# A change to a kernel

A Trainium2 kernel in Tile. Each change is traced through the code before it is run; then its result is given, and at the end why.

## The inputs

From the reference program:

~~~python
D_MODEL = 1024
BATCH = 1
SEQ = 256
DEPTH = 2
CTX_LEN = 256
GRID_W = 64
DA_HEADS = 6
DA_DIM = 32
DA_VDIM = 2 * DA_DIM
MLA_HEADS = 6
MLA_NOPE = 64
MLA_ROPE = 32
MLA_VDIM = 64
MLA_Q_RANK = 256
MLA_KV_RANK = 128
RET_HEADS = 4
RET_DIM = 64
RET_CHUNK = 128
DA_WIDTH = DA_HEADS * DA_VDIM
MLA_WIDTH = MLA_HEADS * MLA_VDIM
RET_WIDTH = RET_HEADS * RET_DIM
MIX_WIDTH = DA_WIDTH + MLA_WIDTH + RET_WIDTH
IN_SPLIT_SIZES = (DA_HEADS * 2 * DA_DIM, DA_HEADS * 2 * DA_DIM, DA_HEADS * DA_VDIM,
                  MLA_Q_RANK, MLA_KV_RANK, MLA_ROPE,
                  RET_WIDTH, RET_WIDTH, RET_WIDTH, RET_WIDTH)
IN_COLS = sum(IN_SPLIT_SIZES)
ATTN_ROT_DIM = 32
ROPE_BASE = 10000.0
Q_BLOCK = 128
N_EXPERTS = 16
N_GROUPS = 4
EXPERTS_PER_GROUP = N_EXPERTS // N_GROUPS
TOPK_GROUP = 1
TOP_K = 2
D_EXPERT = 512
ROUTED_SCALE = 1.0
N_MOD = 6
ALPHA = (2 * DEPTH) ** 0.25
BETA = (8 * DEPTH) ** -0.25
LN_EPS = 1e-5
RMS_EPS = 1e-6
~~~

The reference program's inputs, by name, type and shape:

~~~text
x: float32 [1, 256, 1024]
c: float32 [1, 1024]
ctx: float32 [1, 256, 1024]
c_ctx: float32 [1024]
w_ada: float32 [2, 1024, 6144]
b_ada: float32 [2, 6144]
w_in: float32 [2, 1024, 2592]
da_lambda: float32 [2, 4, 32]
da_subln: float32 [2, 64]
mla_q_norm: float32 [2, 256]
mla_w_uq: float32 [2, 256, 576]
mla_kv_norm: float32 [2, 128]
mla_w_ukv: float32 [2, 128, 768]
ret_decay_f: float32 [2, 4]
ret_decay_b: float32 [2, 4]
w_out: float32 [2, 1024, 1024]
ln1_g: float32 [2, 1024]
ln1_b: float32 [2, 1024]
router_w: float32 [1024, 16]
router_b: float32 [16]
exp_w1: float32 [2, 16, 1024, 512]
exp_w3: float32 [2, 16, 1024, 512]
exp_w2: float32 [2, 16, 512, 1024]
ln2_g: float32 [2, 1024]
ln2_b: float32 [2, 1024]
~~~

## The kernel

This version passes the check below. Parts that the changes do not touch are left out, as marked.

~~~python
import math
from contextlib import ExitStack
import numpy as np
import concourse.bass as bass
import concourse.tile as tile
from concourse import mybir
F32 = mybir.dt.float32
F32R = mybir.dt.float32r
BF = mybir.dt.bfloat16
I32 = mybir.dt.int32
AF = mybir.ActivationFunctionType
ALU = mybir.AluOpType
AX = mybir.AxisListType
# ... lines 14 to 17 left out
LN_EPS = 1e-5
# ... lines 19 to 21 left out
BIG = 8192.0
# ... lines 23 to 89 left out
    slots = np.array([s for plan in PLANS for s in sum(plan, [])])
# ... lines 91 to 95 left out
class Stream:
# ... lines 97 to 100 left out
        self.tiles = {}
# ... lines 102 to 104 left out
    def add_ring(self, pool, bufs, tag, limit, halves=False, most=None):
        self.rings.append({"pool": pool, "free": bufs, "bufs": bufs, "tag": tag, "limit": limit, "halves": halves})
        self.pump(most)
    def drop_ring(self):
        r = self.rings.pop()
        assert r["free"] == r["bufs"], (r["free"], r["bufs"])
# ... lines 111 to 137 left out
    def take(self):
# ... lines 139 to 159 left out
def build(tc, x_in, ctx_in, wada, win, wout, wexp, wqkv, rw, prm_in, bro_in, lnr, cst_in, out, dbg=None):
# ... lines 161 to 163 left out
    V, A = Engine(nc.vector, load, "V"), Engine(nc.scalar, load, "A")
    G, T, S = nc.gpsimd, nc.tensor, nc.sync
# ... lines 166 to 179 left out
        for _, w in CHUNKS:
# ... lines 181 to 195 left out
    def want_exp(l):
        def part(t, lo, hi):
            ss = slots_of(l, t)
# ... lines 199 to 230 left out
    ws = Stream(nc, aps, widths)
    ws.known = marks["known", 0]
    cp = es.enter_context(tc.tile_pool(name="cp", bufs=1))
    ring = es.enter_context(tc.tile_pool(name="ring", bufs=1))
    hlp = es.enter_context(tc.tile_pool(name="hlp", bufs=4))
# ... lines 236 to 245 left out
    def C(name):
        o, n = CST[name]
        return cst[:, o:o + n]
# ... lines 249 to 254 left out
    ident = C("ident")
    eps_l = cp.tile([128, 1], F32, name="eps_l")
# ... lines 257 to 259 left out
    mean_of = cp.tile([128, 1], F32, name="mean_of")
    V.memset(mean_of, 1.0 / 1024)
    tab = cp.tile([128, 1], F32, name="tab")
# ... lines 263 to 265 left out
    def copy(out, in_, eng=None):
        if eng is None:
            n = int(np.prod(out.shape[1:]))
            eng = "A" if load["A"] + n / 1.2 + 170 < load["V"] + n / 0.96 + 70 else "V"
        if eng == "A":
            A.copy(out, in_)
        else:
            V.tensor_copy(out, in_)
    def level():
        load["A"] = load["V"] = 0.0
    def acc():
        return ps.tile([128, 512], F32, tag="acc", name="acc", bufs=2)
    def tpb():
        return ps.tile([128, 512], F32, tag="tp", name="tp", bufs=2)
    def sbig():
        return ps.tile([128, 1024], F32, tag="s", name="s", bufs=2)
# ... lines 282 to 288 left out
        T.matmul(o, lhsT=lh, rhs=rh, start=start, stop=False, skip_group_check=True)
        T.matmul(o, lhsT=lh, rhs=rl, start=False, stop=False, skip_group_check=True)
        T.matmul(o, lhsT=ll, rhs=rh, start=False, stop=stop, skip_group_check=True)
# ... lines 292 to 312 left out
        A.activation(t1, t1, AF.Exp, scale=-1.0)
        V.tensor_scalar_add(t2, t1, 1.0)
        A.activation(t3, t2, AF.Ln)
        V.tensor_scalar(ueq, t2, 1.0, None, op0=ALU.is_equal)
# ... lines 317 to 374 left out
        tp = tpb()
# ... lines 376 to 394 left out
        nc.scalar.dma_start(dst, bass.AP(tensor=src.tensor, offset=src.offset, ap=[[0, 128], [1, 1024]]))
    def spread(dst, src, q0, scale=1.0):
# ... lines 397 to 408 left out
    def lnrow(dst, which, l, queue=None):
        src = lnr[which, l]
        (queue or nc.scalar).dma_start(dst, bass.AP(tensor=src.tensor, offset=src.offset, ap=[[0, 128], [1, 1024]]))
    class Norm:
        def __init__(self, pool, n, bufs=2):
            self.st = pool.tile([128, n, 2, 6], F32, tag="bst", name="bst", bufs=bufs)
            self.mv = pool.tile([128, n, 2], F32, tag="bmv", name="bmv", bufs=bufs)
# ... lines 416 to 419 left out
        def finish(self, shift):
            mv, rs = self.mv, self.rs
# ... lines 422 to 446 left out
            h = p.tile([128, 8, w], F32R, tag="A", name=nm + "H")
# ... lines 448 to 478 left out
    def attention(l, mx, at, hH, hL, mix):
        last = l == DEPTH - 1
        NT = 2 if last else 4
        W = NT * 128
        tiles = range(NT)
# ... lines 484 to 523 left out
        ss = at.tile([128, 2, 4], F32, name="ss")
# ... lines 525 to 556 left out
        kT = mx.tile([96, 6, 512], F32, tag="A", name="kT")
# ... lines 558 to 632 left out
        sums = at.tile([128, NT, 16], F32, name="sums")
# ... lines 634 to 636 left out
        def mean_square(b):
            sq = at.tile([128, 512], F32, tag="w5", name="sq", bufs=3)
# ... lines 639 to 684 left out
                KK = [hlp.tile([128, 2, 512], F32R, tag="wh", name="KK") for _ in range(2)]
                QF = [hlp.tile([128, 2, 512], F32R, tag="wl", name="QF") for _ in range(2)]
# ... lines 687 to 755 left out
        dx = hlp.tile([128, 2, 512], F32, tag="wh", name="dx")
# ... lines 757 to 766 left out
        for d_, (lp, lgx, tab, pc) in enumerate(((lpf, lgf, "cp1", "rp"), (lpb, lgb, "cm", "p"))):
# ... lines 768 to 774 left out
        for dst, src, c0 in ((rkT, zkv, 0), (rqT, zqg, 0), (gT, zqg, 256)):
# ... lines 776 to 801 left out
        stt = hlp.tile([128, 1024], F32, tag="wl", name="ST")
# ... lines 803 to 888 left out
    def second_norm(l):
        xT, x2 = x1t["T"][:, 0], x1t["t"]
        for k in range(8):
            V.tensor_scalar(xT[:, k], xT[:, k], gains("ln2g", l)[:, k:k + 1], gains("ln2b", l)[:, k:k + 1], op0=ALU.mult,
                            op1=ALU.add)
        for i in range(2):
            for n in range(2):
                tp = tpb()
                for k in range(4):
                    T.transpose(tp[:, 128 * k:128 * k + 128], xT[:, 4 * n + k, 128 * i:128 * i + 128], ident)
                copy(x2[:, i, 512 * n:512 * n + 512], tp)
    mixer = Mix(0)
    at_stack = ExitStack()
    at = at_stack.enter_context(tc.tile_pool(name="at0", bufs=1, side="right"))
    xs = []
    for i in range(4):
        t = at.tile([128, 1024], F32, tag="P" if i < 3 else "AT", name="xs", bufs=3 if i < 3 else 2)
        nc.scalar.dma_start(t, (x_in if i < 2 else ctx_in)[128 * (i % 2):128 * (i % 2) + 128, :])
        xs.append(t)
# ... lines 908 to 915 left out
    for l in range(DEPTH):
        last = l == DEPTH - 1
        NT = 2 if last else 4
        W = NT * 128
        tiles = range(NT)
        ns = 1 if last else 2
        if l:
            at_stack = ExitStack()
            at = at_stack.enter_context(tc.tile_pool(name=f"at{l}", bufs=1, side="right"))
# ... lines 925 to 929 left out
        def wout_half(pool, tags):
            for half in range(2):
                raw = ws.take()
                for q in range(2):
                    pieces.append(split(raw[:, 1024 * q:1024 * q + 1024], 1024, pool, tags))
                ws.done()
        wout_half(None, ("wh", "wl"))
        by_time = (0, 1, 2, 6, 7, 3, 4, 5)
        for b in by_time:
            copy(mH[:, b, :], mix[:, b, :])
# ... lines 940 to 946 left out
        lnp = lns.enter_context(tc.tile_pool(name=f"lnp{l}", bufs=1))
# ... lines 948 to 954 left out
        wo = wos.enter_context(tc.tile_pool(name=f"wo{l}", bufs=4, side="right"))
        wout_half(wo, ("oh", "ol"))
        rowt = []
        for s in range(ns):
            for a in range(3):
                t = lnp.tile([128, 1024], F32, name=f"row{a}{s}")
                row(t, l, a, s)
                rowt.append(t)
        rws = lnp.tile([128, ns, 8, 32], F32, name="rws")
        csum = lnp.tile([128, ns, 32], F32, name="csum")
        tp = tpb()
        for s in range(ns):
            for a in range(2):
                G.tensor_tensor(rws[:, s, :, 16 * a:16 * a + 16], rwt, rt_of[l][:, 1 + a, s].unsqueeze(2).to_broadcast([128, 8, 16]),
                                op=ALU.mult)
            for k in range(8):
                T.matmul(tp[:, 32 * s:32 * s + 32], lhsT=one.to_broadcast([128, 128]), rhs=rws[:, s, k],
                         start=(k == 0), stop=(k == 7), skip_group_check=True)
        V.tensor_copy(csum.rearrange("p s c -> p (s c)"), tp[:, :32 * ns])
        lgt = acc()
        lgs = lnp.tile([128, NT, 16], F32, name="lgs")
        rbs = ExitStack()
        for i in tiles:
            st = i // 2
            m2r, gpr, bpr = rowt[3 * st:3 * st + 3]
# ... lines 980 to 982 left out
            xT = lnp.tile([128, 8, 128], F32, tag="xT", name="xT", bufs=2)
            halves = [slice(512 * n, 512 * n + 512) for n in range(2)]
            os_ = []
            for n in range(2):
                o = acc() if n else sbig()[:, 0:512]
                os_.append(o)
# ... lines 989 to 993 left out
            if i == NT - 1:
# ... lines 995 to 1003 left out
                ws.rings[0]["limit"] = marks[l]
                ws.add_ring(ringb, RB[l][0], "w", marks[l], most=None if last else 2)
                if last:
                    ws.add_ring(hlp, 4, ("wh", "wl"), marks[l], True)
            for n, c in enumerate(halves):
                tn = lnp.tile([128, 512], F32, tag="tn", name="tn", bufs=3)
                V.tensor_mul(tn, os_[n], m2r[:, c])
                V.scalar_tensor_tensor(xn[:, c], xn[:, c], ALPHA, tn, op0=ALU.mult, op1=ALU.add)
                tp = tpb()
                for k in range(4):
                    T.transpose(tp[:, 128 * k:128 * k + 128], xn[:, 512 * n + 128 * k:512 * n + 128 * k + 128], ident)
                A.copy(xT[:, 4 * n:4 * n + 4, :], tp.rearrange("p (k t) -> p k t", t=128))
                for k in range(4 * n, 4 * n + 4):
                    T.matmul(lgt[:, 16 * i:16 * i + 16], lhsT=xT[:, k, :], rhs=rws[:, st, k, 0:16], start=(k == 0),
                             stop=(k == 7), skip_group_check=True)
                nrm.half(0, n, xn[:, c])
            mean, rs, shift = nrm.finish(True)[0]
            lg_ = lgs[:, i]
            V.scalar_tensor_tensor(lg_, csum[:, st, 0:16], mean, lgt[:, 16 * i:16 * i + 16], op0=ALU.mult, op1=ALU.subtract)
            V.tensor_scalar(lg_, lg_, rs, -1.0, op0=ALU.mult, op1=ALU.mult)
            V.tensor_tensor(lg_, lg_, csum[:, st, 16:32], op=ALU.add)
            if i == NT - 1:
                A.activation(tab, rs, AF.Sigmoid)
            A.activation(xn, xn, AF.Identity, bias=shift, scale=rs)
            for c, eng in zip(halves, (V, G)):
                eng.tensor_tensor(h2[:, c], xn[:, c], gpr[:, c], op=ALU.mult)
                eng.tensor_tensor(h2[:, c], h2[:, c], bpr[:, c], op=ALU.add)
            if not last:
                nc.scalar.dma_start(h2d[128 * i:128 * i + 128, :], h2)
                if i == NT - 1:
                    ws.pump(after=h2[:, 1023:1024])
        rp_ = rbs.enter_context(tc.tile_pool(name=f"rt{l}", bufs=1, side="right"))
        def small(name, shape, dt=F32):
            return rp_.tile([128] + shape, dt, name=name)
        scr = small("scr", [NT, 16])
        A.activation(scr, lgs, AF.Sigmoid)
        if not last:
            xT = x1t["T"]
            ab = lnp.tile([128, 2, 8], F32, name="ab")
            for a, g in enumerate(("ln1g", "ln1b")):
                V.tensor_scalar_mul(ab[:, a], gains(g, l), ALPHA)
            for k in range(8):
                tp = tpb() if k % 2 else sbig()[:, 0:512]
                for i in tiles:
                    T.transpose(tp[:, 128 * i:128 * i + 128], x1[:, i, 128 * k:128 * k + 128], ident)
                A.activation(xT[:, :, k], tp.rearrange("p (s t) -> p s t", s=2), AF.Identity, bias=ab[:, 1, k:k + 1],
                             scale=ab[:, 0, k:k + 1])
        lns.close()
        ring2 = hps.enter_context(tc.tile_pool(name=f"ringc{l}", bufs=1))
        ws.add_ring(ring2, RB[l][1], "w", marks[l], most=None if last else 0)
        cho = small("cho", [NT, 16])
        V.tensor_tensor(cho, scr, B("rb")[:, None, :].to_broadcast([128, NT, 16]), op=ALU.add)
# ... lines 1056 to 1066 left out
        V.tensor_tensor(g2, g2, g3, op=ALU.max)
# ... lines 1068 to 1070 left out
        def first_max(v, desc, n, outm):
            V.reduce_max(r1, v, axis=AX.X)
            V.tensor_tensor(outm, v, r1.unsqueeze(2).to_broadcast([128, NT, n]), op=ALU.is_equal)
            V.tensor_tensor(outm, outm, desc[:, None, :].to_broadcast([128, NT, n]), op=ALU.mult)
            V.reduce_max(r1, outm, axis=AX.X)
            V.tensor_tensor(outm, outm, r1.unsqueeze(2).to_broadcast([128, NT, n]), op=ALU.is_equal)
        gm = small("gm", [NT, 4])
        first_max(gsv, C("gdesc"), 4, gm)
        cm = small("cm", [NT, 16])
        cmv = cm.rearrange("p i (g e) -> p (i g) e", e=4)
        gb = gm.rearrange("p i g -> p (i g)").unsqueeze(2).to_broadcast([128, NT * 4, 4])
        V.tensor_tensor(cmv, cho.rearrange("p i (g e) -> p (i g) e", e=4), gb, op=ALU.mult)
        gneg = small("gneg", [NT * 4])
        V.tensor_scalar(gneg, gm.rearrange("p i g -> p (i g)"), 1e30, -1e30, op0=ALU.mult, op1=ALU.add)
        V.tensor_tensor(cmv, cmv, gneg.unsqueeze(2).to_broadcast([128, NT * 4, 4]), op=ALU.add)
        o1 = small("o1", [NT, 16])
        o2 = small("o2", [NT, 16])
        first_max(cm, C("edesc"), 16, o1)
        V.scalar_tensor_tensor(cm, o1, -2e30, cm, op0=ALU.mult, op1=ALU.add)
        first_max(cm, C("edesc"), 16, o2)
# ... lines 1091 to 1094 left out
        pp = acc()
        for i in tiles:
            T.matmul(pp[:, 16 * i:16 * i + 16], lhsT=tri_b, rhs=seb[:, i, :], start=True, stop=(i == 0),
                     skip_group_check=True)
            for j in range(i):
                T.matmul(pp[:, 16 * i:16 * i + 16], lhsT=ones_b, rhs=seb[:, j, :], start=False, stop=(j == i - 1),
                         skip_group_check=True)
        for j in tiles:
            T.matmul(pp[:, 16 * NT:16 * NT + 16], lhsT=ones_b, rhs=seb[:, j, :], start=(j == 0), stop=(j == NT - 1))
        per_expert = small("pos1", [NT, 16])
        V.scalar_tensor_tensor(per_expert, pp[:, :16 * NT].rearrange("p (i e) -> p i e", e=16), 1.0, se, op0=ALU.add,
                               op1=ALU.mult)
        def CL(name):
            return C(name)[:, 16 * l:16 * l + 16]
        def on_tiles(pos, p):
            n = pos.shape[2]
            def bc(name):
                return CL(name)[:, None, 0:n].to_broadcast([128, NT, n])
# ... lines 1113 to 1115 left out
            V.scalar_tensor_tensor(pos, p, -1.0, t, op0=ALU.add, op1=ALU.add)
# ... lines 1117 to 1119 left out
        V.scalar_tensor_tensor(key, pp[:, 16 * NT:16 * NT + 16], 16.0, C("keya"), op0=ALU.mult, op1=ALU.add)
# ... lines 1121 to 1124 left out
        V.tensor_tensor(s256, key.unsqueeze(1).to_broadcast(bc3), key.unsqueeze(2).to_broadcast(bc3), op=ALU.is_gt)
        V.reduce_sum(rank, s256, axis=AX.X)
        V.tensor_tensor(slot_of, rank.unsqueeze(1).to_broadcast(bc3), CL("srank").unsqueeze(2).to_broadcast(bc3),
                        op=ALU.is_equal)
        def by_slot(dst, src):
            V.tensor_tensor(s256, slot_of, src.unsqueeze(1).to_broadcast(bc3), op=ALU.mult)
            V.reduce_sum(dst, s256, axis=AX.X)
        eid = small("eid", [16])
        eidi = small("eidi", [16], I32)
        by_slot(eid, C("eidx"))
        V.tensor_copy(eidi, eid)
        _, regs = nc.values_load_multi_w_load_instructions(
            eidi[0:1, 0:16], engines=[mybir.EngineType.SP], min_val=0, max_val=NE - 1,
            skip_runtime_bounds_check_because="the numbers of the sixteen experts")
        slot_expert.update({(l, s): r for s, r in enumerate(regs)})
        ws.known = marks[l]
        if last:
            ws.pump()
        pos1 = small("pos1s", [NT, 16])
        posm = small("posm", [NT, 16])
        for i in tiles:
            by_slot(pos1[:, i], per_expert[:, i])
        on_tiles(posm, pos1)
        exs = ExitStack()
        ex = exs.enter_context(tc.tile_pool(name=f"ex{l}", bufs=1))
        NM = 2 if last else 3
        VX = small("VX", [NM, 16])
        gt = small("gt", [NT, 16])
        def gates_of():
            V.tensor_mul(gt, scr, se)
            den = small("den", [NT])
            V.reduce_sum(den, gt, axis=AX.X)
            V.reciprocal(den, den)
            V.tensor_tensor(gt, gt, den.unsqueeze(2).to_broadcast([128, NT, 16]), op=ALU.mult)
        def tiles_beyond():
            nxf = small("nxf", [1])
            V.reduce_sum(nxf, VX.rearrange("p m e -> p (m e)"), axis=AX.X)
            nxi = small("nxi", [1], I32)
            V.tensor_copy(nxi, nxf)
            return nc.values_load(nxi[0:1, 0:1], min_val=0, max_val=16 * NM,
                                  skip_runtime_bounds_check_because="at most so many tiles for each expert")
        def next_beyond():
            wx = small("xw", [NM, 16])
            V.tensor_tensor(wx, VX, C("xdesc")[:, :16 * NM].rearrange("p (m e) -> p m e", e=16), op=ALU.mult)
            xr = small("xr", [1])
            wxf = wx.rearrange("p m e -> p (m e)")
            V.reduce_max(xr, wxf, axis=AX.X)
            V.tensor_scalar(wxf, wxf, xr, None, op0=ALU.is_equal)
            V.tensor_sub(VX, VX, wx)
            eo = small("eo", [16])
            V.reduce_sum(eo, wx.rearrange("p m e -> p e m"), axis=AX.X)
            xs_ = small("xs", [16])
            xb = small("xb", [1])
            V.reduce_sum(xs_[:, :NM], wx, axis=AX.X)
            V.tensor_mul(xs_[:, :NM], xs_[:, :NM], C("iota")[:, 1:NM + 1])
            V.reduce_sum(xb, xs_[:, :NM], axis=AX.X)
            V.tensor_scalar_mul(xb, xb, 128.0)
            ei = small("ei", [1], I32)
            V.tensor_mul(xs_, eo, eid)
            ef = small("ef", [1])
            V.reduce_sum(ef, xs_, axis=AX.X)
            V.tensor_copy(ei, ef)
            t16 = small("t16", [NT, 16])
            pj = small("pj", [NT])
# ... lines 1189 to 1197 stand in the diff
            V.tensor_scalar(t, C("iota"), pj[:, i:i + 1], None, op0=ALU.is_equal)
            return t
        def beyond_products(xo, ei, yy, halves_of_tile):
            e_reg = nc.values_load(ei[0:1, 0:1], engines=[mybir.EngineType.SP], min_val=0, max_val=NE - 1,
                                   skip_runtime_bounds_check_because="the number of one of the sixteen experts")
            hh = sbig()
            uo = ex.tile([128, 512], F32, tag="u", name="uo", bufs=2)
            for c in range(6):
                wt = halves_of_tile()
                for k in range(2):
                    S.dma_start(wt[k], wexp[l, bass.ds(e_reg, 1), c, :, 1024 * k:1024 * k + 1024].rearrange("a p f -> (a p) f"))
                if c < 4:
                    for k in range(4):
                        kk = 4 * (c % 2) + k
                        T.matmul(hh[:, 512 * (c // 2):512 * (c // 2) + 512], lhsT=xo[kk // 4][:, kk % 4, :],
                                 rhs=wt[k // 2][:, 512 * (k % 2):512 * (k % 2) + 512], start=(kk == 0), stop=(kk == 7))
                if c == 3:
                    A.activation(uo, hh[:, 0:512], AF.Sigmoid)
                    V.tensor_mul(uo, uo, hh[:, 0:512])
                    V.tensor_mul(uo, uo, hh[:, 512:1024])
                    tp = tpb()
                    for k in range(4):
                        T.transpose(tp[:, 128 * k:128 * k + 128], uo[:, 128 * k:128 * k + 128], ident)
                    V.tensor_copy(xo[0], tp.rearrange("p (k t) -> p k t", t=128))
                if c >= 4:
                    for k in range(2):
                        kk = 2 * (c - 4) + k
                        for n in range(2):
                            T.matmul(yy[:, 512 * n:512 * n + 512], lhsT=xo[0][:, kk, :],
                                     rhs=wt[k][:, 512 * n:512 * n + 512], start=(kk == 0),
                                     stop=(kk == 3), skip_group_check=True)
        halves = [slice(512 * n, 512 * n + 512) for n in range(2)]
        plan = PLANS[l]
        NX = len(plan)
        Os, OTs, gms, xs_of, us, ys_of = {}, {}, {}, {}, {}, {}
        only_pe = {mybir.EngineType.PE}
# ... lines 1234 to 1237 left out
        def ones_at(t):
            Os[t] = []
            for i in tiles:
                O = rp_.tile([128, 128], F32, tag="O", name="O", bufs=2 * NT)
                for n, s in enumerate(slots_of(l, t)):
                    pos = (pos0 if s < 2 else posm)[:, i, s:s + 1]
                    if n == 0:
                        V.tensor_scalar(O, C("iota"), pos, None, op0=ALU.is_equal)
                    else:
                        V.scalar_tensor_tensor(O, C("iota"), pos, O, op0=ALU.is_equal, op1=ALU.add)
                Os[t].append(O)
        def sums_at(o, O, of):
            for i in tiles:
                T.matmul(o, lhsT=O[i], rhs=of(i), start=(i == 0), stop=(i == NT - 1), skip_group_check=True)
# ... lines 1252 to 1261 stand in the diff
            for i in tiles:
                T.transpose(tp[:, 128 * i:128 * i + 128], O[i], ident)
            copy(dst, tp[:, 0:W])
        def mm6(ops, start, stop, order):
            same = ops[0][0] is ops[1][0]
            for j, ps_ in enumerate(order):
                for n, (o, lh, ll, rh, rl) in enumerate(ops):
                    T.matmul(o, lhsT=ll if ps_ == 2 else lh, rhs=rl if ps_ == 1 else rh,
                             start=start and j == 0 and not (same and n), stop=stop and j == 2 and not (same and not n),
                             skip_group_check=True)
        PF = 512
        def wsplit(raw):
            h = hlp.tile([128, 1024], F32R, tag="wh", name="wh")
            lo = hlp.tile([128, 1024], F32R, tag="wl", name="wl")
            A.copy(h, raw)
            c = 1024 - PF
            V.tensor_tensor(lo[:, :c], raw[:, :c], h[:, :c].bitcast(F32), op=ALU.subtract)
            G.tensor_tensor(lo[:, c:], raw[:, c:], h[:, c:].bitcast(F32), op=ALU.subtract)
            return h, lo
        def up(t, between):
            o = sbig()
            x = xs_of.pop(t)
            for c in range(4):
                if len(plan[t]) == 1:
                    xH, xL = x
                    raw = ws.take()
# ... lines 1288 to 1293 left out
                    ws.done()
                else:
                    for c2 in range(2):
                        raw = ws.take()
                        for q in range(2):
                            kk = 4 * (c % 2) + 2 * c2 + q
                            for r0, r1, e in groups(t):
                                T.matmul(o[r0:r1, halves[c // 2]], lhsT=x[:, kk, r0:r1], rhs=raw[e][:, halves[q]],
                                         start=(kk == 0), stop=(kk == 7), skip_group_check=True)
                        ws.done()
                for s in between[c]:
                    s()
            u = ex.tile([128, 512], F32, tag="u", name="u", bufs=2)
# ... lines 1307 to 1309 left out
            us[t] = u
        def hidden(t):
            u = us[t]
            tp = tpb()
            for k in range(4):
                T.transpose(tp[:, 128 * k:128 * k + 128], u[:, 128 * k:128 * k + 128], ident)
            uH = ex.tile([128, 4, 128], F32R, tag="uH", name="uH", bufs=2)
            d = uH.rearrange("p k t -> p (k t)")
            if len(plan[t]) == 1:
                uL = ex.tile([128, 4, 128], F32R, tag="uL", name="uL", bufs=2)
                A.copy(d, tp)
                V.tensor_sub(uL.rearrange("p k t -> p (k t)"), tp, d.bitcast(F32))
                us[t] = uH, uL
            else:
                copy(d.bitcast(F32), tp)
                us[t] = uH[:].bitcast(F32)
        def down(t, between=((),) * 4, final=None):
            o = sbig()
            u = us.pop(t)
            if len(plan[t]) == 1:
                uH, uL = u
                for kk in range(4):
                    if kk % 2 == 0:
                        raw = ws.take()
                    h, lo = wsplit(raw[:, 1024 * (kk % 2):1024 * (kk % 2) + 1024])
                    mm6([(o[:, halves[n]], uH[:, kk, :], uL[:, kk, :], h[:, halves[n]], lo[:, halves[n]])
                         for n in range(2)], kk == 0, kk == 3, (0, 1, 2))
                    if kk % 2:
                        ws.done()
                    for s in between[kk]:
                        s()
            else:
                for kk in range(4):
                    raw = ws.take()
                    for n in range(2):
                        for r0, r1, e in groups(t):
                            T.matmul(o[r0:r1, halves[n]], lhsT=u[:, kk, r0:r1], rhs=raw[e][:, halves[n]],
                                     start=(kk == 0), stop=(kk == 3), skip_group_check=True)
                    ws.done()
                    for s in between[kk]:
                        s()
            ys_of[t] = []
            for n in range(2):
                yH = ex.tile([128, 512], F32R, tag="yH", name="yH", bufs=2)
                yL = ex.tile([128, 512], F32R, tag="yL", name="yL", bufs=2)
                src = o[:, halves[n]]
                if final is not None:
                    ym = ex.tile([128, 512], F32, tag="u", name="ym", bufs=2)
                    V.tensor_mul(ym, src, final[:, halves[n]])
                    src = ym
                A.copy(yH, src)
                V.tensor_sub(yL, src, yH.bitcast(F32))
                ys_of[t].append((yH, yL))
        def from_ring():
            t = ringb.tile([128, 2048], F32, tag="w", name="wo", bufs=RB[l][0])
# ... lines 1365 to 1375 stand in the diff
            V.tensor_tensor(end, end, cnt, op=ALU.add)
            for m in range(NM):
                V.tensor_scalar(VX[:, m, :], end, 128.0 * (m + 1), None, op0=ALU.is_gt)
        if last:
            at_slots()
            f = x1t["f"]
            G.memset(f, 0.0)
            gains1 = ex.tile([16, 128], F32, name="gains1")
            for n in range(2):
                nc.scalar.dma_start(gains1[8 * n:8 * n + 8], lnr[n, l].rearrange("(k c) -> k c", c=128))
            def first_gain(which, op):
                lr = ex.tile([128, 1024], F32, name="lr")
                spread(lr, gains1, 8 * which, ALPHA)
                for i in tiles:
                    G.tensor_tensor(x1[:, i, :], x1[:, i, :], lr, op=op)
            def pick(dst, O):
                for k2 in range(2):
                    tp = tpb()
                    for kk in range(4):
                        k = 4 * k2 + kk
                        for i in tiles:
                            T.matmul(tp[:, 128 * kk:128 * kk + 128], lhsT=h2a[:, i, 128 * k:128 * k + 128], rhs=O[i],
                                     start=(i == 0), stop=(i == NT - 1), skip_group_check=True)
                    copy(dst[:, 4 * k2:4 * k2 + 4, :].rearrange("p k t -> p (k t)"), tp)
            def dispatch(j):
                xs_of[j] = ex.tile([128, 8, 128], F32, tag="x", name="x", bufs=2)
                pick(xs_of[j], Os[j])
            def to_tokens(j):
                O = Os.pop(j)
                OTs[j] = rp_.tile([128, W], F32R, tag="OT", name="OT", bufs=3)
                transposed_ones(OTs[j], O)
                gms[j] = rp_.tile([128, 1], F32, tag="gp", name="gp", bufs=2)
                gates_at(j, O, acc())(gms[j])
            def combine(j, n, dst):
                yH, yL = ys_of[j][n]
                for i in tiles:
                    oc = acc()
                    OT = OTs[j][:, 128 * i:128 * i + 128]
                    T.matmul(oc, lhsT=OT, rhs=yH, start=True, stop=False, skip_group_check=True)
                    T.matmul(oc, lhsT=OT, rhs=yL, start=False, stop=True, skip_group_check=True)
                    d = dst(i)[:, halves[n]]
                    V.tensor_add(d, d, oc)
            def combines(j):
                return [lambda n=n: combine(j, n, lambda i: f[:, i]) for n in range(2)]
            ones_at(0)
            dispatch(0)
            with tc.manual_schedule(engines=only_pe):
# ... lines 1423 to 1426 left out
                down(0)
            level()
            m5r = ex.tile([128, 1024], F32, name="m5r")
            spread(m5r, rows_of[l], 48)
            with tc.manual_schedule(engines=only_pe):
                for j in range(1, NX):
# ... lines 1433 to 1435 left out
                    if j != 2:
                        steps[2] = combines(0 if j == 1 else j - 2)
                    if j + 1 < NX:
                        ones_at(j + 1)
                    up(j, steps)
                    if j in (2, 4):
                        first_gain(j // 2 - 1, (ALU.mult, ALU.add)[j // 2 - 1])
                    if j + 1 < NX:
                        dispatch(j + 1)
                    if j > 1:
                        down(j - 1)
                hidden(NX - 1)
                first, second = combines(NX - 2)
                def so_far():
                    for i in tiles:
                        for c in halves:
                            G.tensor_tensor(f[:, i, c], f[:, i, c], m5r[:, c], op=ALU.mult)
                            G.tensor_tensor(x1[:, i, c], x1[:, i, c], f[:, i, c], op=ALU.add)
                down(NX - 1, [[first], [second, so_far], [], []], m5r)
                for n in range(2):
                    combine(NX - 1, n, lambda i: x1[:, i])
            rows2 = ring2.tile([128, 2048], F32, tag="w", name="rows2", bufs=RB[l][1])
            g2r, b2r = rows2[:, 0:1024], rows2[:, 1024:2048]
            lnrow(g2r, 2, l, S)
            lnrow(b2r, 3, l, S)
            for _ in range(3):
                ws.drop_ring()
            with tc.For_i(0, tiles_beyond(), 1):
                ei, pj, gj = next_beyond()
                gp = acc()
# ... lines 1466 to 1472 stand in the diff
                V.tensor_copy(ot, gp[:, 0:W])
                xo = ex.tile([128, 8, 128], F32, name="xo", tag="x", bufs=2)
                pick(xo, O)
                yy = sbig()
                beyond_products((xo[:, 0:4], xo[:, 4:8]), ei, yy, from_ring)
                for n in range(2):
                    yo = ex.tile([128, 512], F32, tag="yH", name="yo", bufs=2)
                    V.scalar_tensor_tensor(yo, yy[:, halves[n]], gpl, m5r[:, halves[n]], op0=ALU.mult, op1=ALU.mult)
                    for i in tiles:
                        oc = acc()
                        T.matmul(oc, lhsT=ot[:, 128 * i:128 * i + 128], rhs=yo, start=True, stop=True)
                        V.tensor_add(x1[:, i, halves[n]], x1[:, i, halves[n]], oc)
            for i in tiles:
                nrm = Norm(ex, 1)
                for c in halves:
                    nrm.half(0, c.start // 512, x1[:, i, c])
                mean, rs, shift = nrm.finish(False)[0]
                for c in halves:
                    r = x1[:, i, c]
                    V.scalar_tensor_tensor(r, r, mean, g2r[:, c], op0=ALU.subtract, op1=ALU.mult)
                    V.scalar_tensor_tensor(r, r, rs, b2r[:, c], op0=ALU.mult, op1=ALU.add)
# ... lines 1494 to 1503 stand in the diff
            for t in xg:
                A.activation(t.rearrange("p (a b) -> p a b", b=128), ident.unsqueeze(1).to_broadcast([128, 8, 128]),
# ... lines 1506 to 1520 stand in the diff
            def to_tokens(t):
                OTs[t] = rp_.tile([128, W], F32R, tag="OT", name="OT", bufs=NXG + 3)
                transposed_ones(OTs[t], Os.pop(t))
            def place(dst, x, ll=None):
                for g in range(2):
                    tp = tpb()
                    for k in range(4):
                        T.transpose(tp[:, 128 * k:128 * k + 128], x[:, 512 * g + 128 * k:512 * g + 128 * k + 128], ident)
                    d = dst[:, 4 * g:4 * g + 4, :].rearrange("p k t -> p (k t)")
                    A.copy(d, tp)
                    if ll is not None:
                        V.tensor_sub(ll[:, 4 * g:4 * g + 4, :].rearrange("p k t -> p (k t)"), tp, d.bitcast(F32))
            def tokens(t):
                xH = ex.tile([128, 8, 128], F32R, tag="xH", name="xH")
                if len(plan[t]) == 1:
                    xL = ex.tile([128, 8, 128], F32R, tag="xL", name="xL")
                    place(xH, xg[t % NXG], xL)
                    xs_of[t] = xH, xL
                else:
                    xs_of[t] = xH[:].bitcast(F32)
                    place(xs_of[t], xg[t % NXG])
            def add_to_stream(k, oc):
                for s in range(2):
                    V.scalar_tensor_tensor(xT[:, s, k], oc[:, 256 * s:256 * s + 256], modT[l][:, 5, k, s:s + 1],
                                           xT[:, s, k], op0=ALU.mult, op1=ALU.add)
            def combine(t, k):
                c = slice(128 * (k % 4), 128 * (k % 4) + 128)
                oc = acc()
# ... lines 1549 to 1554 stand in the diff
            with tc.manual_schedule(engines=only_pe):
                for t in range(2):
                    ones_at(t)
                    lists(t)
                ws.pump(after=gms[1])
                for t in range(2):
                    to_tokens(t)
                at_slots()
                ones_at(2)
                lists(2)
                to_tokens(2)
                tokens(0)
                for t in range(NX):
                    steps = combines(t - 2) if t > 1 else [[] for _ in range(4)]
                    if t:
                        steps[0].insert(0, lambda t=t: hidden(t - 1))
                    if t + NXG < NX:
                        ones_at(t + NXG)
                    up(t, steps)
                    if t + 1 < NX:
                        tokens(t + 1)
                    more = [[], [lambda t=t: lists(t + NXG)], [], [lambda t=t: to_tokens(t + NXG)]]
                    if t + NXG >= NX:
                        more = [[]] * 4
                    if t:
                        down(t - 1, more)
                    else:
# ... lines 1582 to 1640 stand in the diff
            for s in range(2):
# ... lines 1642 to 1649 stand in the diff
                        A.activation(hf[:, kk], x[:, kk], AF.Identity, bias=hsc[:, 1, k, s:s + 1], scale=hsc[:, 0, k, s:s + 1])
                    A.copy(hH[:, 2 * g:2 * g + 2, c], hf)
                    for kk in range(2):
                        k = 2 * g + kk
                        (G if kk else V).tensor_tensor(low(hL, k)[:, 0, c], hf[:, kk], hH[:, k, c].bitcast(F32),
                                                       op=ALU.subtract)
        exs.close()
        hps.close()
    es.close()
_IN = ["x_in", "ctx_in", "wada", "win", "wout", "wexp", "wqkv", "rw", "prm", "bro", "lnr", "cst"]
def layout(i):
    a = {k: np.asarray(v) for k, v in i.items()}
# ... lines 1662 to 1667 left out
    for l in range(2):
        w = a["w_in"][l]
        p = []
        for name, n in CHUNKS:
            m = np.concatenate([w[:, lo:hi] for lo, hi in CHUNK_COLS[name]], axis=1)
            p.append(m.reshape(2, 4, 128, n).transpose(0, 2, 1, 3).reshape(-1))
        parts.append(np.concatenate(p))
# ... lines 1675 to 1679 left out
    r["wexp"] = np.concatenate([e1, e3, e2], axis=2)
    wq = a["mla_w_uq"].reshape(2, 2, 128, 576).transpose(0, 2, 1, 3).reshape(2, 128, 1152)
    wkv = a["mla_w_ukv"].reshape(2, 128, 6, 2, 64).transpose(0, 1, 3, 2, 4).reshape(2, 128, 768)
    r["wqkv"] = np.concatenate([wq, wkv], axis=2)
# ... lines 1684 to 1686 left out
    dec = np.stack([a["ret_decay_f"], a["ret_decay_b"]], axis=1)
    lgp = np.repeat(dec.reshape(8, 2), 64, axis=1).T
    r["prm"] = c(np.concatenate([
        cols(a["c"], 8), cols(a["c_ctx"], 8), np.concatenate([a["da_subln"].T] * 2, axis=0),
        cols(a["mla_q_norm"], 4), cols(a["mla_kv_norm"], 2), lgp, cols(a["ln1_g"], 16), cols(a["ln1_b"], 16),
        cols(a["ln2_g"], 16), cols(a["ln2_b"], 16), cols(a["b_ada"], 96)], axis=1))
# ... lines 1693 to 1696 left out
def kernel(**inputs):
# ... lines 1698 to 1701 left out
    args = [nc.dram_tensor(f"in_{n}_dram", arrays[n].shape, F32, kind="ExternalInput").ap() for n in _IN]
    args.append(nc.dram_tensor("out_0_dram", (256, 1024), F32, kind="ExternalOutput").ap())
# ... lines 1704 to 1707 left out
~~~

## The check

Each version is built for the chip and then run in the instruction-level simulator with its race detector on. The run must end, and the outputs must be finite and agree with the reference within bounds. A version can fail by a data race, a semaphore race, a deadlock, NaN or inf, wrong values, a read of memory that it has not written, or a refusal by the build. The simulator fills memory that was never written with NaN and refuses most reads of bytes that still belong to an earlier tile. Tile gives a tile its slot at its first write; tiles of one tag take their slots in the order in which the code first writes them, while other ready work may be reordered; a deadlock over slots is found when the kernel is built.

## Change 1, to the kernel above

~~~diff
--- before.py
+++ after.py
@@ -1189,9 +1189,10 @@
             V.tensor_tensor(t16, posm, eo[:, None, :].to_broadcast([128, NT, 16]), op=ALU.mult)
             V.reduce_sum(pj, t16, axis=AX.X)
             V.tensor_scalar(pj, pj, xb, None, op0=ALU.subtract)
-            V.tensor_tensor(t16, gts, eo[:, None, :].to_broadcast([128, NT, 16]), op=ALU.mult)
-            gj = small("gj", [NT])
-            V.reduce_sum(gj, t16, axis=AX.X)
+            V.tensor_tensor(t16, gts[:, :, :, 0], eo[:, None, :].to_broadcast([128, NT, 16]), op=ALU.mult)
+            gj = small("gj", [NT, 2])
+            V.reduce_sum(gj[:, :, 0], t16, axis=AX.X)
+            V.tensor_copy(gj[:, :, 1], gts[:, :, 0, 1])
             return ei, pj, gj
         def ones_beyond(i, pj):
             t = rp_.tile([128, 128], F32, tag="Ob", name="Ob", bufs=2)
@@ -1252,10 +1253,10 @@
         def gates_at(t, O, o):
             ss = slots_of(l, t)
             w = len(ss)
-            sums_at(o[:, 0:w], O, lambda i: (gt if ss[0] < 2 else gts)[:, i, ss[0]:ss[0] + w])
+            sums_at(o[:, 0:2 * w], O, lambda i: (first_two if ss[0] < 2 else gts)[:, i, ss[0]:ss[0] + w])
             def take(dst):
                 for n, (_, p0, np_) in enumerate(plan[t]):
-                    V.tensor_copy(dst[p0:p0 + np_], o[p0:p0 + np_, n:n + 1])
+                    V.tensor_copy(dst[p0:p0 + np_], o[p0:p0 + np_, 2 * n:2 * n + 1])
             return take
         def transposed_ones(dst, O):
             tp = tpb()
@@ -1365,11 +1366,17 @@
             return t[:, 0:1024], t[:, 1024:2048]
         gates_of()
         cnt = small("cnt", [16])
-        gts = small("gts", [NT, 16])
+        first_two = small("first_two", [NT, 2, 2])
+        gts = small("gts", [NT, 16, 2])
+        for i in tiles:
+            for x in (first_two, gts):
+                G.tensor_scalar(x[:, i, :, 1], C("p").to_broadcast([128, x.shape[2]]), 1.0, 128.0 * i + 1.0, op0=ALU.mult,
+                                op1=ALU.add)
+        V.tensor_copy(first_two[:, :, :, 0], gt[:, :, 0:2])
         def at_slots():
             by_slot(cnt, pp[:, 16 * NT:16 * NT + 16])
             for i in tiles:
-                by_slot(gts[:, i], gt[:, i])
+                by_slot(gts[:, i, :, 0], gt[:, i])
             end = small("end", [16])
             V.tensor_tensor(end, cnt, CL("thr"), op=ALU.is_gt)
             V.tensor_tensor(end, end, CL("beyond"), op=ALU.mult)
@@ -1466,7 +1473,7 @@
                 O = [ones_beyond(i, pj) for i in tiles]
                 for i in tiles:
                     T.transpose(gp[:, 128 * i:128 * i + 128], O[i], ident)
-                sums_at(gp[:, 256:257], O, lambda i: gj[:, i:i + 1])
+                sums_at(gp[:, 256:258], O, lambda i: gj[:, i])
                 gpl = small("gpl", [1])
                 V.tensor_copy(gpl, gp[:, 256:257])
                 ot = ex.tile([128, 512], F32, tag="u", name="ot", bufs=2)[:, 0:W]
@@ -1494,10 +1501,6 @@
                     (S if i else nc.scalar).dma_start(out[128 * i:128 * i + 128, c], r)
             rbs.close()
         else:
-            info = small("info", [NT, 2])
-            for i in tiles:
-                G.tensor_scalar(info[:, i, 0:1], C("p"), 1.0, 128.0 * i, op0=ALU.mult, op1=ALU.add)
-                G.tensor_scalar(info[:, i, 1:2], C("p"), 0.0, 1.0, op0=ALU.mult, op1=ALU.add)
             tmpi = small("tmpi", [1])
             NXG = 3
             xg = [ex.tile([128, 1024], F32, name=f"xg{n}", tag=f"xg{n}") for n in range(NXG)]
@@ -1506,15 +1509,14 @@
                              AF.Copy, scale=0.0)
             def gather(x, ll):
                 gi = rp_.tile([128, 1], I32, tag="gi", name="gi", bufs=4)
-                V.tensor_scalar(tmpi, ll[:, 1:2], -BIG, BIG, op0=ALU.mult, op1=ALU.add)
-                V.tensor_add(gi, tmpi, ll[:, 0:1])
+                V.tensor_scalar(tmpi, ll[:, 1:2], 0.0, BIG, op0=ALU.is_equal, op1=ALU.mult)
+                V.scalar_tensor_tensor(gi, ll[:, 1:2], -1.0, tmpi, op0=ALU.add, op1=ALU.add)
                 G.indirect_dma_start(out=x, out_offset=None, in_=h2d[:, :],
                                      in_offset=bass.IndirectOffsetOnAxis(ap=gi, axis=0),
                                      bounds_check=W - 1, oob_is_err=False)
             def lists(t):
                 ll = acc()
-                sums_at(ll[:, 0:2], Os[t], lambda i: info[:, i, :])
-                take = gates_at(t, Os[t], ll[:, 2:4])
+                take = gates_at(t, Os[t], ll)
                 gather(xg[t % NXG], ll)
                 gms[t] = rp_.tile([128, 1], F32, tag="gp", name="gp", bufs=NXG + 2)
                 take(gms[t])
@@ -1549,6 +1551,10 @@
                 for n, y in enumerate(ys_of[t][k // 4]):
                     T.matmul(oc, lhsT=y[:, c], rhs=OTs[t], start=(n == 0), stop=(n == 1), skip_group_check=True)
                 add_to_stream(k, oc)
+            def tile2(tag, name):
+                return ex.tile([128, 2, 256], F32, tag=tag, name=name, bufs=2)
+            def from_hlp():
+                return [hlp.tile([128, 1024], F32R, tag=t, name="wo")[:].bitcast(F32) for t in ("wh", "wl")]
             def combines(t):
                 return [[lambda k=k: combine(t, k) for k in (2 * q, 2 * q + 1)] for q in range(4)]
             level()
@@ -1582,59 +1588,64 @@
                         for x in sum(more, []):
                             x()
                 hidden(NX - 1)
-                A.activation(tab, us[NX - 1][0][:, 0, 0:1].bitcast(F32), AF.Sqrt, bias=eps_l, scale=0.0)
-                down(NX - 1, combines(NX - 2))
-                for k in range(8):
-                    combine(NX - 1, k)
-            for _ in range(2):
-                ws.drop_ring()
             with tc.For_i(0, tiles_beyond(), 1):
                 ei, pj, gj = next_beyond()
                 O = [rp_.tile([128, 128], F32, tag="O", name="O", bufs=2 * NT) for _ in tiles]
                 for i in tiles:
                     V.tensor_scalar(O[i], C("iota"), pj[:, i:i + 1], None, op0=ALU.is_equal)
                 ll = acc()
-                sums_at(ll[:, 0:2], O, lambda i: info[:, i, :])
-                sums_at(ll[:, 2:3], O, lambda i: gj[:, i:i + 1])
+                sums_at(ll[:, 0:2], O, lambda i: gj[:, i])
                 gather(xg[0], ll)
                 gpl = small("gpl", [1])
-                V.tensor_copy(gpl, ll[:, 2:3])
+                V.tensor_copy(gpl, ll[:, 0:1])
                 ot = rp_.tile([128, W], F32R, tag="OT", name="ot", bufs=NXG + 3)[:].bitcast(F32)
                 transposed_ones(ot, O)
                 xo = ex.tile([128, 8, 128], F32R, tag="xH", name="xo")[:].bitcast(F32)
                 place(xo, xg[0])
                 yy = sbig()
-                beyond_products((xo[:, 0:4], xo[:, 4:8]), ei, yy, from_ring)
+                beyond_products((xo[:, 0:4], xo[:, 4:8]), ei, yy, from_hlp)
                 yo = ex.tile([128, 8, 128], F32R, tag="xL", name="yo")[:].bitcast(F32)
                 V.tensor_scalar_mul(yo, yy.rearrange("p (k c) -> p k c", c=128), gpl)
                 for k in range(8):
                     oc = acc()
                     T.matmul(oc, lhsT=yo[:, k], rhs=ot, start=True, stop=True)
                     add_to_stream(k, oc)
-            def tile2(tag, name):
-                return ex.tile([128, 2, 256], F32, tag=tag, name=name, bufs=2)
-            stats = []
-            for s in range(2):
-                mean, msq = acc()[:, 0:256], sbig()[:, 0:256]
-                sums = tile2("yL", "sums")[:, 0]
+            st = sbig()
+            with tc.manual_schedule(engines=only_pe):
+                down(NX - 1, combines(NX - 2))
                 for k in range(8):
-                    T.matmul(mean, lhsT=mean_of.to_broadcast([128, 128]), rhs=xT[:, s, k], start=(k == 0), stop=(k == 7),
-                             skip_group_check=True)
-                    sq = sums if k == 0 else tile2("uH", "sq")[:, 0]
-                    A.activation(sq, xT[:, s, k], AF.Square)
-                    if k:
-                        V.tensor_add(sums, sums, sq)
-                T.matmul(msq, lhsT=mean_of.to_broadcast([128, 128]), rhs=sums, start=True, stop=True)
-                mr = tile2("yH", "mr")
-                A.copy(mr[:, 0], mean)
-                A.activation(mr[:, 1], mean, AF.Square)
-                V.tensor_tensor(mr[:, 1], msq, mr[:, 1], op=ALU.subtract)
-                A.activation(mr[:, 1], mr[:, 1], AF.Sqrt, bias=eps_l)
-                V.reciprocal(mr[:, 1], mr[:, 1])
-                stats.append(mr)
+                    combine(NX - 1, k)
+                    last_sq = tile2("yL" if k < 4 else "uH", "sq").rearrange("p s t -> p (s t)")
+                    A.activation(last_sq, xT[:, :, k], AF.Square)
+                    for n, x in enumerate((xT[:, :, k], last_sq.rearrange("p (s t) -> p s t", s=2))):
+                        for i in tiles:
+                            T.matmul(st[:, 2 * i + n:2 * i + n + 1], lhsT=x[:, i // 2, 128 * (i % 2):128 * (i % 2) + 128],
+                                     rhs=mean_of, start=(k == 0), stop=(k == 7), skip_group_check=True)
+            for _ in range(2):
+                ws.drop_ring()
             ws.rings[0]["limit"] = 10 ** 9
             ws.known = marks["known", 1]
             ws.pump()
+            A.activation(tab, last_sq[:, 0:1], AF.Sqrt, bias=eps_l, scale=0.0)
+            mv = small("mv", [4, 2])
+            ab_ = small("ab_", [2, 4])
+            V.tensor_copy(mv, st[:, 0:8].rearrange("p (i a) -> p i a", a=2))
+            V.tensor_tensor(ab_[:, 0], mv[:, :, 0], mv[:, :, 0], op=ALU.mult)
+            V.scalar_tensor_tensor(ab_[:, 0], mv[:, :, 1], LN_EPS, ab_[:, 0], op0=ALU.add, op1=ALU.subtract)
+            V.reciprocal(ab_[:, 0], ab_[:, 0])
+            A.activation(ab_[:, 0], ab_[:, 0], AF.Sqrt)
+            V.scalar_tensor_tensor(ab_[:, 1], mv[:, :, 0], -1.0, ab_[:, 0], op0=ALU.mult, op1=ALU.mult)
+            stats = []
+            for s in range(2):
+                tp = tpb()
+                for a in range(2):
+                    for i in range(2):
+                        c = 256 * a + 128 * i
+                        T.matmul(tp[:, c:c + 128], lhsT=ab_[:, a, 2 * s + i:2 * s + i + 1].to_broadcast([128, 128]), rhs=ident,
+                                 start=True, stop=True, skip_group_check=True)
+                r = tile2("yH", "r")
+                A.copy(r.rearrange("p a t -> p (a t)"), tp)
+                stats.append(r)
             rbs.close()
             mixer = Mix(l + 1)
             hH, hL = mixer.pair("h", 512)
@@ -1642,8 +1653,8 @@
                 c = slice(256 * s, 256 * s + 256)
                 for g in range(4):
                     x = xT[:, s, 2 * g:2 * g + 2]
-                    V.tensor_tensor(x, x, stats[s][:, 0:1].to_broadcast([128, 2, 256]), op=ALU.subtract)
-                    (G if g % 2 else V).tensor_tensor(x, x, stats[s][:, 1:2].to_broadcast([128, 2, 256]), op=ALU.mult)
+                    for a, op in ((0, ALU.mult), (1, ALU.add)):
+                        (G if g % 2 and a else V).tensor_tensor(x, x, stats[s][:, a:a + 1].to_broadcast([128, 2, 256]), op=op)
                     hf = tile2(("u", "uH", "uL")[g % 3], "hf")
                     for kk in range(2):
                         k = 2 * g + kk
~~~

### Trace

1. The diff, hunk by hunk.
- `next_beyond`: `gj` grows to `[NT, 2]`; column 0 from `gts[:, :, :, 0]`, column 1 from `gts[:, :, 0, 1]`.
- `gates_at`: output widens to `o[:, 0:2*w]`, source `first_two` or `gts`; `take` reads column `2n`.
- New `first_two` `[NT,2,2]`, `gts` `[NT,16,2]`; GpSimd writes plane 1, VectorE plane 0.
- Last-layer loop: `sums_at` writes `gp[:, 256:258]`.
- `info` removed.
- `gather`: index built from `ll[:, 1:2]` alone.
- `lists`: one `sums_at` into `ll` (tag `acc`).
- `tile2` moved up; new `from_hlp` (tags `wh`, `wl`).
- Layer 0: `For_i` moved ahead of `down(NX - 1)`, weights from `from_hlp`; statistics now go through `st = sbig()`, `last_sq`, `mv`, `ab_`, `tpb()`.
- Normalisation: multiply then add, from `stats`.

2. Plane 1 of `first_two` and `gts`. The GpSimd line writes `p*1.0 + 128*i + 1`: for i=0, values 1..128; for i=3, 385..512. All operands are SBUF, which GpSimd may use. It stands outside `at_slots`, before any `lists`. Plane 0 of `first_two` is copied from `gt` after `gates_of()`. Plane 0 of `gts` is written in `at_slots()`; `lists(0)` and `lists(1)` come earlier and need `ss[0] < 2`, the same condition under which the old code read `gt`. `PLANS` is left out.

3. `gates_at`. With w=1 the rhs is `[128,1,2]`, two columns, matching `o[:, 0:2]`. With w slots, column 2n is the gate of slot n, which `take` reads as `2*n:2*n+1`. Column 1 is the token number plus one, equal for every slot, so `ll[:, 1:2]` serves all rows of the tile. Each `sums_at` in `gates_at` is one group, `start=(i == 0)`, alone in its `acc` bank. These indices agree.

4. `gather`. Empty row: `ll[:,1]` = 0, `tmpi` = 8192, `gi` = 8191, above `bounds_check` 511 and skipped by `oob_is_err=False`. Token 300: `ll[:,1]` = 301, `tmpi` = 0, `gi` = 300. Each instruction has one PSUM tensor input. The result matches the old indices for filled rows.

5. Last-layer loop. Transposes fill `gp[:, 0:256]` (W=256), then the group at 256:258 starts. Its start clears bits only, and the transposed data stays readable for `V.tensor_copy(ot, gp[:, 0:W])`. `gpl` still reads column 256, the gate.

6. The moved loop: does it starve on slots?
- `from_hlp` takes one `wh` and one `wl` of four each; `wsplit` tiles are consumed inside `up`/`down`, and the `hlp` ring is added only `if last`.
- `sbig` (bufs 2): `yy` and `hh`; the `o` of `up(NX-1)` and `down(NX-2)` have been read before the loop.
- Tag `u` (bufs 2): `uo`; `hidden(NX-1)` has consumed `u`.
- Tag `OT` (bufs 6): `OTs[NX-2]`, `OTs[NX-1]` stay live, `ot` makes three.
- `xH`, `xL`: `up(NX-1)` consumed `xs_of`. `uH`/`uL` and `yH`/`yL` stay live across the loop, which allocates none of those tags.
No cycle appears in the printed lines. `add_to_stream` is additive into `xT`, so the earlier loop position keeps the sum.

7. `last_sq` slots. For k=0..3 the tag is `yL` (bufs 2), held by the two `yL` tiles of `ys_of[NX-1]`. Tile n=0 is read by `combine` for k=0..3, tile n=1 for k=4..7. Question: `last_sq` at k=0 needs a third `yL` slot, free only after `combine(NX-1, 3)`. Under `manual_schedule(engines=only_pe)` the `st` matmuls for k=0, which read `last_sq`, stand in TensorE's order before the matmuls of `combine(NX-1, 1)`.

8. Following that chain. `down` allocates `yL` for n=0 and n=1 with `bufs=2`, and both are written before `combine(NX-1, 0)`. `combine(t, k)` reads `ys_of[t][k // 4]`, both `yH` and `yL`. So:
- Square at k=0 waits for a `yL` slot;
- slot 0 is released after the matmul of `combine(NX-1, 3)` that reads it, slot 1 after `combine(NX-1, 7)`;
- those matmuls stand behind the k=0 `st` matmuls with n=1, whose `lhsT` is `last_sq`;
- those wait for Square at k=0.
The Trainium skill, page "TensorE: Matmul & The Clock Gate", states that matmuls start and complete in program order. With TensorE's order held as written, this is a cycle. `tile2` uses pool `ex`, tag `yL`, `bufs=2`, the same as `down`, so no third slot exists. The old `sums = tile2("yL", ...)` came after all eight combines, which is the protection that went with the removed block. Only a scheduler free to move the combines ahead of the `st` matmuls would escape; the definition of `manual_schedule` is not printed, but its block covers these lines and names TensorE. A slot deadlock is found when the kernel is built.

9. The `st` accumulation, should the build get through. Eight columns 0..7 lie in one bank, all 128 partitions. At k=0 each of the eight matmuls has `start=True`, in column order 0,2,4,6,1,3,5,7. The Trainium skill, page "PSUM — Partial Sum Buffer", says a starting matmul clears the written-bits of the whole bank, and that a later matmul overwrites where the bit is clear. After k=0 only column 7 has its bit. At k=1 columns 0..6 are overwritten, column 7 adds; k=2..7 add. Seven columns lose the features of block k=0, one eighth of each sum. `skip_group_check=True` silences the group check.

10. Its size. The mean of squares is about 7/8 of the true one, so the reciprocal deviation is about 7% high for tiles 0..2; tile 3 has a short mean only. The variance stays positive while the mean is small, so values are finite and wrong.

11. Remaining places. `mv` reads `st[:, 0:8]`, all written. `ab_[:, 0]` = sqrt(1/(msq + eps − mean²)), `ab_[:, 1]` = −mean·rstd. The broadcast matmuls against `ident` are single start-and-stop writes to disjoint columns, giving plane a, token `128*i + t`; multiply by plane 0 then add plane 1 is the normalisation. `r` takes tag `yH` after the combines. The GpSimd add reads SBUF only. For k=4..7 `last_sq` uses `uH`, free after `down(NX-1)`; `tab` reads the k=7 tile, which is written.

12. Weighing. Two faults follow from printed lines. The `yL` cycle of step 8 arises at build time and so comes first, provided `manual_schedule` fixes TensorE's order as its arguments indicate. The cleared bits of step 9 give wrong values on every schedule, but only in a run. A pass is close to excluded. The forecast is a deadlock over the `yL` slots, with wrong values as the second outcome.

Verdict before the run: it deadlocks (chance of passing: 2 in 100).

### Result

The version deadlocked.

~~~text
DeadlockException: Deadlock detected!
Tile wh_7033 (needed by I-7035, InstTensorCopy from kernel.py::158) is waiting for a slot of tag 'wh' (without tag= or offset=, a tile's tag is its name) of pool 'hlp' (bufs=4); all of that tag's slots are held by wh_6950, wh_6954, wh_6960, wh_6964.
Tile w150_7041 (needed by I-7042, InstDMACopy from kernel.py::135) is waiting for a slot of tag 'w' of pool 'ring' (bufs=3); all of that tag's slots are held by w147_6845, w148_6958, w149_6968.
Tile sq_6725 (needed by I-6726, InstActivation from kernel.py::158) is waiting for a slot of tag 'yL' of pool 'ex0' (bufs=2); all of that tag's slots are held by yL_6713, yL_6717.
If the tiles on a line above must be live at the same time, raise bufs= for their tag or give some of them another tag.
  line 1715, in kernel: with tile.TileContext(nc, schedule_with_timeline_sim=True) as tc:
~~~

## Trying a fix

Steps 7 and 8 found it: `sq_6725` is the k=0 square, and `yL_6713` and `yL_6717` are the two tiles of `ys_of[NX - 1]`. The waits on `wh` and `w` are likely downstream of it. The patch also mends the starts of step 9.

~~~diff
--- before.py
+++ after.py
@@ -1616,10 +1616,11 @@
                 for k in range(8):
                     combine(NX - 1, k)
-                    last_sq = tile2("yL" if k < 4 else "uH", "sq").rearrange("p s t -> p (s t)")
+                    last_sq = tile2("uL" if k < 4 else "uH", "sq").rearrange("p s t -> p (s t)")
                     A.activation(last_sq, xT[:, :, k], AF.Square)
                     for n, x in enumerate((xT[:, :, k], last_sq.rearrange("p (s t) -> p s t", s=2))):
                         for i in tiles:
                             T.matmul(st[:, 2 * i + n:2 * i + n + 1], lhsT=x[:, i // 2, 128 * (i % 2):128 * (i % 2) + 128],
-                                     rhs=mean_of, start=(k == 0), stop=(k == 7), skip_group_check=True)
+                                     rhs=mean_of, start=(k == 0 and n == 0 and i == 0),
+                                     stop=(k == 7 and n == 1 and i == NT - 1), skip_group_check=True)
             for _ in range(2):
                 ws.drop_ring()
~~~

The last readers of `uL` and `uH` are the matmuls of `down(NX - 1)`, ahead of every square, so no slot waits on a later combine. Both tags keep two slots of 2 KiB per partition. One start clears the bank; the other seven columns overwrite at k=0 and then add, the idiom of `mm6`. The remaining risk is a fault behind the deadlock: the moved loop, the left-out code after it, or the bounds on the values. Chance of passing: 86 in 100.

The patched version passed the check.

The run confirms that the deadlock is gone and that the patched version passes the check; it was not run on a chip. The patch cures the fault and keeps the whole change: the squares only move to `uL`, whose readers are done. A third `yL` slot, 2 KiB per partition more, should break the cycle too if the room is there; no run tried it. No run tested the start-flag hunk alone, so the need for it rests on the rule for the written-bits. That hunk is not quite the idiom of `mm6`, as the text before the run calls it: the test `ops[0][0] is ops[1][0]` drops the second start where both products add into one and the same output, while here one start serves eight separate columns of a bank.

## Why change 1 failed

The deciding rule, from message and code: a third tile of a two-slot tag waits for a release, and here the releasing matmuls stand behind the ones that need the new tile. In the kernel before the change, the `yL` tile `sums` was written only after all eight combines.

The second fault was never run alone. The Trainium skill, page "PSUM — Partial Sum Buffer", says that each start clears the bank's written-bits on the 32-partition quadrants that the matmul writes. Groups on separate columns that are open together in the same bank and quadrants may therefore have only one start between them, on the first matmul issued there.

On a chip. The build stops while the instructions are being ordered, so no program exists and nothing reaches a chip.

The trace in hindsight. Step 8 decided it, and it holds: the Square at k=0 needs a third `yL` slot, freed only by matmuls that stand behind the ones reading `last_sq`.

The result settles the doubt of steps 8 and 12 about `manual_schedule`, whose definition is not printed: the build did not move the combines ahead of the `st` matmuls. Step 2 rested on the left-out `PLANS`, and step 6 on the left-out bodies of `Stream` and `up`; the patched version keeps the early `lists` calls and the moved loop, which closes both for this check. The fault of steps 9 and 10 was mended before any run could show it.

To carry over. When a change borrows an existing pool tag for a new tile, count the tiles of that tag still live at its first write and find their last readers. If no slot is free, and the readers whose end would free one all stand, in a fixed engine order, behind an instruction that needs the new tile, no slot is released.
